# Reordering of the last GLU product's units to mix DMA-made and VectorE-made weight sums, new filler counts for it and for the last keys product, and dropped queueing edges in `fill`

A Trainium2 kernel in Tile, reviewed for correctness before it was run.

## The reference

~~~python
import math, functools
import jax, jax.numpy as jnp
from jax import lax
import numpy as np
D_MODEL = 4096
BATCH = 1
SEQ = 256
DEPTH = 1
CHUNK = 64
LEFT_CHUNKS = 8
BAND = LEFT_CHUNKS + 1
ATT_WIDTH = D_MODEL // 2
CONV_WIDTH = D_MODEL - ATT_WIDTH
N_HEADS = 16
HEAD_DIM = ATT_WIDTH // N_HEADS
MAX_REL = 256
CONV_K = 31
PLE_DIM = 256
EPS = 1e-6
NEG_INF = -1e30
IN_COLS = 4 * ATT_WIDTH + 3 * CONV_WIDTH
kernel_name = "hymba_chunked_attn_conformer_conv_block"
def rms_norm(x, g):
    xf = x.astype(jnp.float32)
    y = xf * lax.rsqrt(jnp.mean(xf * xf, axis=-1, keepdims=True) + EPS)
    return (y * g.astype(jnp.float32)).astype(x.dtype)
def layer_norm(x, g, b):
    xf = x.astype(jnp.float32)
    mu = jnp.mean(xf, axis=-1, keepdims=True)
    xc = xf - mu
    var = jnp.mean(xc * xc, axis=-1, keepdims=True)
    y = xc * lax.rsqrt(var + EPS) * g.astype(jnp.float32) + b.astype(jnp.float32)
    return y.astype(x.dtype)
def rel_bias(table):
    i = np.arange(CHUNK)[:, None, None]
    j = np.arange(BAND)[None, :, None]
    k = np.arange(CHUNK)[None, None, :]
    dist = (LEFT_CHUNKS - j) * CHUNK + i - k
    idx = np.clip(dist, -MAX_REL, MAX_REL) + MAX_REL
    return table[:, idx].astype(jnp.float32)
def chunked_attention(q, k, v, table):
    B, T, H, Dh = q.shape
    NC = T // CHUNK
    qc = (q * (Dh ** -0.5)).reshape(B, NC, CHUNK, H, Dh)
    pad = ((0, 0), (LEFT_CHUNKS * CHUNK, 0), (0, 0), (0, 0))
    kc = jnp.pad(k, pad).reshape(B, NC + LEFT_CHUNKS, CHUNK, H, Dh)
    vc = jnp.pad(v, pad).reshape(B, NC + LEFT_CHUNKS, CHUNK, H, Dh)
    s = jnp.stack(
        [jnp.einsum('bcqhd,bckhd->bhcqk', qc, kc[:, j:j + NC],
                    preferred_element_type=jnp.float32) for j in range(BAND)],
        axis=4)
    s = s + rel_bias(table)[None, :, None]
    valid = (np.arange(NC)[:, None] - LEFT_CHUNKS + np.arange(BAND)[None, :]) >= 0
    s = jnp.where(valid[None, None, :, None, :, None], s, NEG_INF)
    pr = jax.nn.softmax(s.reshape(B, H, NC, CHUNK, BAND * CHUNK), axis=-1)
    pr = pr.reshape(B, H, NC, CHUNK, BAND, CHUNK).astype(v.dtype)
    o = functools.reduce(
        lambda acc, t: acc + t,
        [jnp.einsum('bhcqk,bckhd->bcqhd', pr[:, :, :, :, j], vc[:, j:j + NC]) for j in range(BAND)])
    return o.reshape(B, T, H * Dh)
def conv_module(a, g, w_dw, b_dw, ln_g, ln_b, w_pw, b_pw):
    u = a * jax.nn.sigmoid(g)
    u = jnp.pad(u, ((0, 0), (CONV_K - 1, 0), (0, 0)))
    u = lax.conv_general_dilated(
        u, w_dw[:, None, :], window_strides=(1,), padding='VALID',
        dimension_numbers=('NWC', 'WIO', 'NWC'),
        feature_group_count=CONV_WIDTH) + b_dw
    u = jax.nn.silu(layer_norm(u, ln_g, ln_b))
    return u @ w_pw + b_pw
def setup_inputs(seed: int = 0) -> dict:
    key = jax.random.key(seed)
    ks = jax.random.split(key, 20)
    n = jax.random.normal
    f = jnp.float32
    return {
        "x": n(ks[0], (BATCH, SEQ, D_MODEL), f),
        "p": n(ks[1], (DEPTH, BATCH, SEQ, PLE_DIM), f),
        "norm_in_g": 1.0 + 0.05 * n(ks[2], (DEPTH, D_MODEL), f),
        "w_in": n(ks[3], (DEPTH, D_MODEL, IN_COLS), f) * D_MODEL ** -0.5,
        "rel_table": 0.1 * n(ks[4], (DEPTH, N_HEADS, 2 * MAX_REL + 1), f),
        "w_dw": n(ks[5], (DEPTH, CONV_K, CONV_WIDTH), f) * CONV_K ** -0.5,
        "b_dw": 0.02 * n(ks[6], (DEPTH, CONV_WIDTH), f),
        "conv_ln_g": 1.0 + 0.05 * n(ks[7], (DEPTH, CONV_WIDTH), f),
        "conv_ln_b": 0.02 * n(ks[8], (DEPTH, CONV_WIDTH), f),
        "w_pw": n(ks[9], (DEPTH, CONV_WIDTH, CONV_WIDTH), f) * CONV_WIDTH ** -0.5,
        "b_pw": 0.02 * n(ks[10], (DEPTH, CONV_WIDTH), f),
        "attn_out_g": 1.0 + 0.05 * n(ks[11], (DEPTH, ATT_WIDTH), f),
        "conv_out_g": 1.0 + 0.05 * n(ks[12], (DEPTH, CONV_WIDTH), f),
        "w_out": n(ks[13], (DEPTH, D_MODEL, D_MODEL), f) * D_MODEL ** -0.5,
        "ple_norm_g": 1.0 + 0.05 * n(ks[14], (DEPTH, D_MODEL), f),
        "w_ple_gate": n(ks[15], (DEPTH, D_MODEL, D_MODEL), f) * D_MODEL ** -0.5,
        "b_ple_gate": 0.02 * n(ks[16], (DEPTH, D_MODEL), f),
        "w_ple": n(ks[17], (DEPTH, PLE_DIM, D_MODEL), f) * PLE_DIM ** -0.5,
        "final_g": 1.0 + 0.05 * n(ks[18], (D_MODEL,), f),
    }
def reference(x, p, norm_in_g, w_in, rel_table, w_dw, b_dw, conv_ln_g, conv_ln_b,
              w_pw, b_pw, attn_out_g, conv_out_g, w_out, ple_norm_g, w_ple_gate,
              b_ple_gate, w_ple, final_g):
    B, T, _ = x.shape
    h = x
    for i in range(DEPTH):
        xn = rms_norm(h, norm_in_g[i])
        proj = xn @ w_in[i]
        q, k, v, z_a, a_c, g_c, z_c = jnp.split(
            proj, np.cumsum([ATT_WIDTH] * 4 + [CONV_WIDTH] * 2)[:6].tolist(), axis=-1)
        shp = (B, T, N_HEADS, HEAD_DIM)
        y_a = chunked_attention(q.reshape(shp), k.reshape(shp), v.reshape(shp), rel_table[i])
        y_a = rms_norm(y_a, attn_out_g[i]) * jax.nn.silu(z_a)
        y_c = conv_module(a_c, g_c, w_dw[i], b_dw[i], conv_ln_g[i], conv_ln_b[i], w_pw[i], b_pw[i])
        y_c = rms_norm(y_c, conv_out_g[i]) * jax.nn.silu(z_c)
        h = h + jnp.concatenate([y_a, y_c], axis=-1) @ w_out[i]
        gate = jax.nn.sigmoid(rms_norm(h, ple_norm_g[i]) @ w_ple_gate[i] + b_ple_gate[i])
        h = h + gate * (p[i] @ w_ple[i])
    return rms_norm(h, final_g)
_drawn_inputs = setup_inputs
def setup_inputs(seed=0):
    import zlib
    import numpy as np
    out = dict(_drawn_inputs(seed))
    spreads = {}
    factors = {'b_dw': 3.814,
     'conv_ln_g': 2.827,
     'conv_ln_b': 8.0,
     'b_pw': 5.087,
     'attn_out_g': 3.434,
     'conv_out_g': 3.451,
     'ple_norm_g': 27.21,
     'b_ple_gate': 64.0}
    for name, (base, spread) in spreads.items():
        noise = np.random.default_rng([zlib.crc32(name.encode()), seed]).standard_normal(out[name].shape)
        drawn = base * np.exp(spread * noise) if base else spread * noise
        out[name] = __import__('jax').numpy.asarray(drawn.astype(out[name].dtype))
    for name, factor in factors.items():
        out[name] = (out[name] * factor).astype(out[name].dtype)
    return out
~~~

## The kernel before

This version passed the check below.

Parts that the change does not touch are left out, as marked.

~~~python
from collections import deque
from contextlib import ExitStack, contextmanager
from functools import partial
import concourse.bass as bass
import concourse.tile as tile
from concourse import mybir
from concourse.masks import make_identity
from concourse._compat import with_exitstack
F32 = mybir.dt.float32
F32R = mybir.dt.float32r
AF = mybir.ActivationFunctionType
ALU = mybir.AluOpType
AX = mybir.AxisListType
P = 128
NB = 512
KC = 2
WARM = (5, 3, 2)
EPS = 1e-6
NEG = -1e30
@with_exitstack
def hybrid_block(
    ctx: ExitStack,
# ... lines 23 to 43 left out
):
    nc = tc.nc
    _, T, D = x.shape
    NH = T // P
    AW = attn_out_g.shape[1]
    CW = conv_out_g.shape[1]
    H = rel_table.shape[1]
    HD = AW // H
    TAPS = w_dw.shape[1]
    PAD = TAPS - 1
    PLE = p.shape[3]
    KD = D // P
    KCW = CW // P
    GH = NB // HD
    MAXR = (rel_table.shape[2] - 1) // 2
    assert HD == P and NH == 2
    sides = [tc.nc.default_side, bass.opposite_side(tc.nc.default_side)]
    def pool(name, bufs, stack=ctx, side=0, **kw):
        return stack.enter_context(tc.tile_pool(name=name, bufs=bufs, side=sides[side], **kw))
# ... lines 63 to 73 left out
    def tmp_psum():
        return ps_tmp.tile([P, 512], F32, tag="tmp", name="tmp_ps")
    pin = tc.keep_in_program_order
    gin_rows = spool.tile([KD, P], F32, tag="s", name="gin_rows")
# ... lines 78 to 81 left out
    x_first = act.tile([P, NH, NB], F32, tag="act", name="xin")
    def two_columns(w, kb, col, apart):
        rows = w[kb * P : (kb + 1) * P, :]
        return bass.AP(
            tensor=rows.tensor, offset=rows.offset + col,
            ap=[list(rows.ap[0]), [apart, 2], [1, NB]],
        )
    w_first = [wpool.tile([P, 2, NB], F32, tag="w", name="wt") for _ in range(2)]
    for j, col in enumerate((o_a, o_g)):
        nc.scalar.dma_start(w_first[0][:, j], w_in0[:P, col : col + NB])
    for lo, hi in ((0, P), (P, 2 * P), (2 * P, NB)):
        nc.sync.dma_start(
            x_first[:, :, lo:hi], x[0, :, lo:hi].rearrange("(h q) n -> q h n", q=P)
        )
    pin(nc.sync.dma_start(w_first[1], two_columns(w_in0, 1, o_a, o_g - o_a)))
    idle = spool.tile([P, NB], mybir.dt.bfloat16, tag="pT", name="idle")
    nc.vector.memset(idle, 0.0)
    idle_out = cpool.tile([P, 1], F32, name="idle_out")
    pin(nc.scalar.activation(idle_out, idle[:, :1], AF.Sigmoid))
    idle_ps = tmp_psum()
    def warm(n):
        for _ in range(n):
            pin(nc.tensor.matmul(idle_ps, idle[:, :P], idle, start=True, stop=True))
    warm(WARM[0])
    ident = cpool.tile([P, P], F32, name="ident")
    make_identity(nc, ident)
    mean_w = spool.tile([P, P], F32, name="mean_w", bufs=1)
    nc.gpsimd.memset(mean_w, 1.0 / CW)
    mhalf = cpool.tile([P, NH], F32, name="mhalf")
    nc.gpsimd.memset(mhalf, -0.5)
    def rsqrt(dst, src, n):
        nc.vector.tensor_scalar(dst, src, 1.0 / n, EPS, ALU.mult, ALU.add)
        nc.gpsimd.tensor_tensor(dst, dst, mhalf[:, : dst.shape[1]], ALU.pow)
    gin_ps = tmp_psum()
    pin(nc.tensor.transpose(gin_ps[:, :KD], gin_rows, ident[:KD, :KD]))
    warm(WARM[1])
    g_in = cpool.tile([P, KD], F32, name="g_in")
    pin(nc.vector.tensor_copy(g_in, gin_ps[:, :KD]))
    def big_tile(pool=None):
        return (pool or big).tile([P, 4, 2, T], F32R, tag="big", name="big_t")
    def split_from_psum(dst, i, src, scale):
        hi, lo = dst[:, i, 0, :], dst[:, i, 1, :]
        return (
            nc.scalar.activation(hi, src, AF.Identity, scale=scale),
            nc.vector.scalar_tensor_tensor(
                lo, src, scale, hi.bitcast(F32), ALU.mult, ALU.subtract
            ),
        )
    last_transpose = []
    def transposed(src, blocks, then=lambda ins: None):
        pt = tmp_psum()
        for i, b in enumerate(blocks):
            for h in range(NH):
                last_transpose[:] = [
                    nc.tensor.transpose(
                        pt[:, i * T + h * P : i * T + (h + 1) * P],
                        src[:, h, b] if len(src.shape) == 4 else src[:, h, b * P : (b + 1) * P],
                        ident,
                    )
                ]
                then(*last_transpose)
        return [pt[:, i * T : (i + 1) * T] for i in range(len(blocks))]
    later = deque()
    def fill(n):
        with queued_behind(recent[1:]):
            for _ in range(min(n, len(later))):
                later.popleft()()
    def weight_parts(w, col, k0, kc, tiles=None):
        wt = wpool.tile([P, KC, NB], F32, tag="w", name="wt")
        nc.sync.dma_start(
            wt[:, :kc, :],
            w[k0 * P : (k0 + kc) * P, col : col + NB].rearrange("(k q) n -> q k n", q=P),
        )
        return parts_of(wt, kc, tiles)[0]
    def part_tiles():
        return [wpool.tile([P, KC, NB], F32R, tag=tag, name=tag, bufs=3) for tag in ("wh", "wl")]
    def parts_of(wt, kc, tiles=None):
        if tiles is None:
            tiles = part_tiles()
        wh, wl = tiles
        made = (
            nc.scalar.copy(wh[:, :kc, :], wt[:, :kc, :]),
            nc.vector.tensor_tensor(
                wl[:, :kc, :], wt[:, :kc, :], wh[:, :kc, :].bitcast(F32), ALU.subtract
            ),
        )
        recent[:] = made
        return (wh, wl), made
    recent = []
    @contextmanager
    def queued_behind(made):
        with ExitStack() as queued:
            for ins in made:
                queued.enter_context(tc.issue_after(ins.ins))
            yield
    def accumulate(acc, h, lhs, kb, wh, wl, k, kblocks, then=lambda ins: None):
        t, i = lhs[kb // 4], kb % 4
        xh = t[:, i, 0, h * P : (h + 1) * P]
        xl = t[:, i, 1, h * P : (h + 1) * P]
        for kind in range(3):
            a, b = ((xh, wh), (xl, wh), (xh, wl))[kind]
            then(
                nc.tensor.matmul(
                    acc, a, b[:, k, :],
                    start=kb == 0 and kind == 0, stop=kb == kblocks - 1 and kind == 2,
                )
            )
    def product(w, col, lhs, kblocks, pool=None, tag="acc", fills=2):
        acc = [
            (pool or ps_acc).tile([P, NB], F32, tag=tag, name=f"acc{h}") for h in range(NH)
        ]
        for k0 in range(0, kblocks, KC):
            kc = min(KC, kblocks - k0)
            wh, wl = weight_parts(w, col, k0, kc)
            for k in range(kc):
                for h in range(NH):
                    accumulate(acc[h], h, lhs, k0 + k, wh, wl, k, kblocks)
            fill(fills)
        return acc
    def sum_rows():
        return [spool.tile([P, NB], F32, tag="row", name="comb", bufs=3) for _ in range(2)]
    def combined_parts(dst, at, s, a, a01, a11, g, then=lambda ins: None):
        a00, a10 = a[:, :P], a[:, P:]
        s3, s5, s2, s4 = (s[:, i * P : (i + 1) * P] for i in range(4))
        stt = nc.vector.scalar_tensor_tensor
        then(nc.vector.tensor_tensor(s3, a00, a10, ALU.subtract))
        then(stt(s5, a11, g, a10, ALU.mult, ALU.subtract))
        then(stt(s2, s5, -1.0, a00, ALU.mult, ALU.subtract))
        then(stt(s4, a01, g, s2, ALU.mult, ALU.add))
        def split():
            hi, lo = dst[:, at : at + 2, 0, :], dst[:, at : at + 2, 1, :]
            src = s.rearrange("q (i t) -> q i t", t=T)
            then(nc.scalar.copy(hi, src))
            then(nc.vector.tensor_tensor(lo, src, hi.bitcast(F32), ALU.subtract))
        return split
    def combine(dst, at, pts, g):
        a, s = sum_rows()
        nc.scalar.activation(a[:, :T], pts[0], AF.Identity, scale=g[:, :1])
        combined_parts(dst, at, s, a[:, :T], pts[1][:, :P], pts[1][:, P:], g[:, 1:2])()
    def combine_again(dst, at, t, i, rows, then=lambda ins: None):
        a, s = rows
        then(
            nc.vector.tensor_tensor(
                a.rearrange("q (i t) -> q i t", t=T), t[:, i : i + 2, 0, :].bitcast(F32),
                t[:, i : i + 2, 1, :].bitcast(F32), ALU.add,
            )
        )
        return combined_parts(dst, at, s, a[:, :T], a[:, T : T + P], a[:, T + P :], 1.0, then)
    def comb_tile(combs, n_kept=0):
        if len(combs) < D // NB // 2 - 1 + n_kept:
            combs.append(big_tile(more))
        else:
            combs.append(keep.tile([P, 4, 2, T], F32R, tag="comb", name="comb_t"))
    def operand(src, g, c, tiles, combs, pool=None, combined=True):
        t = big_tile(pool)
        if c % 2 == 0:
            comb_tile(combs)
        for pair in range(2):
            blocks = (2 * pair, 2 * pair + 1)
            pts = transposed(src, blocks)
            for b, pt in zip(blocks, pts):
                split_from_psum(t, b, pt, g[:, b : b + 1])
            if pair == 0 and combined:
                combine(combs[c // 2], 2 * (c % 2), pts, g[:, :2])
        tiles.append(t)
    def pair_parts(src):
        tiles = [upool.tile([P, 2, NB], F32R, tag=tag, name=tag) for tag in ("uh", "ul")]
        return parts_of(src, 2, tiles)[0]
    def units(text):
        return [(int(u.rstrip("*+")), u[-1] if u[-1] in "*+" else "") for u in text.split()]
    dense = units("1 0* 3 2* 5 4* 6* 7 8* 9 10* 11 12* 14* 13 15")
    first = units("0 1 3 5 7 9 11 13 15 2* 8 4* 10 6* 12 14")
    early = units("1 3 5 0+ 7 9 2+ 11 13 4+ 15 8 6+ 10 12 14")
    early_six = units("1 3 5 7 0* 9 2* 11 4* 13 6* 15 8* 10* 12 14")
    early_fills = (5, 6, 1, 5, 6, 1, 5, 6, 1, 5, 6, 1, 2, 5, 5, 4)
    six_fills = (4, 6, 7, 1, 5, 1, 5, 1, 5, 1, 2, 4, 6, 6, 6, 4)
    final = units("1 0* 3 2* 5 4* 6* 7 8* 9 10* 12* 11 13 14 15")
    late = units("1 3 5 7 9 11 13 15 0* 2 4* 6 8* 10* 12 14")
    def mixed_product(
        w, col, lhs, comb, order, on_helpers, ahead=None, fills=(0,), on_begin=None, apart=NB,
        left=(), begin=None,
    ):
        c = [[ps_acc.tile([P, NB], F32, tag="acc", name=f"acc{h}{j}") for j in range(2)] for h in range(NH)]
        helper = {}
        begun, ends = set(), {}
        n_left = len(left) // 2
        for n, (_, seven) in enumerate(order[: len(order) - n_left]):
            for name in ("P1", "P5", "P6", "P7", "P2", "P3", "P4") if seven else ("P2", "P3", "P4", "X"):
                ends[name] = n
        banks = {"P2": c[0][0], "P3": c[0][1], "P4": c[1][0], "X": c[1][1]}
        made, held = [], []
        def add_left(h, js, out=None, cols=slice(None)):
            for m in range(0, len(held), 2):
                for j in js:
                    dst = c[h][j] if out is None else out[:, cols]
                    for i, (kb, (wh, wl)) in enumerate(held[m : m + 2]):
                        xh, xl = block(kb, h)
                        for kind, (a, b) in enumerate(((xh, wh), (xl, wh), (xh, wl))):
                            pin(
                                nc.tensor.matmul(
                                    dst, a, b[:, j, cols],
                                    start=out is not None and m + i + kind == 0,
                                    stop=m + i + 1 == len(held) and kind == 2,
                                )
                            )
        def add(name, x, w2, n, final, kinds=range(3), then=lambda ins: None):
            for kind in kinds:
                a, b = ((x[0], w2[0]), (x[1], w2[0]), (x[0], w2[1]))[kind]
                made.append(
                    nc.tensor.matmul(
                        banks[name], a, b, start=name not in begun,
                        stop=final and ends[name] == n and kind == 2 and not (left and name in "P2 P3 P4"),
                    )
                )
                begun.add(name)
                then(made[-1])
        def block(kb, h):
            t = lhs[kb // 4]
            return [t[:, kb % 4, q, h * P : (h + 1) * P] for q in range(2)]
        def add_plain(n, k, wh, wl, **kw):
            pair = order[n][0]
            for j in range(2):
                for h in range(NH):
                    name = (("P2", "P3"), ("P4", "X"))[h][j]
                    add(name, block(2 * pair + k, h), (wh[:, j], wl[:, j]), n, k == 1, **kw)
        sums = {}
        def sums_ahead(n):
            for m in range(n, min(n + 3, len(order))):
                if order[m][1] != "+" or m in sums:
                    continue
                ua = sums[m] = upool.tile([P, 2, NB], F32, tag="u", name="ua")
                rows = w[2 * order[m][0] * P : (2 * order[m][0] + 1) * P, :]
                step = P * rows.ap[0][0]
                def columns(first, step):
                    return bass.AP(
                        tensor=rows.tensor, offset=rows.offset + first,
                        ap=[list(rows.ap[0]), [step, 2], [1, NB]],
                    )
                nc.sync.dma_start(ua, columns(col + apart, 0))
                nc.gpsimd.dma_start(ua, columns(col, step + apart), accum_op=ALU.add)
        done, after = 0, ExitStack()
        if begin:
            done, behind = begin(add_plain)
            for ins in behind:
                after.enter_context(tc.issue_after(ins.ins))
        last_seven = max((n for n, (_, seven) in enumerate(order) if seven), default=None)
        for n, (pair, seven) in enumerate(order):
            if n < done:
                continue
            if ahead:
                ahead(pair)
            wts = []
            for k in range(2):
                wt = wpool.tile([P, 2, NB], F32, tag="w", name="wt")
                if seven == "+" and k == 0:
                    nc.sync.dma_start(wt[:, 0], w[2 * pair * P : (2 * pair + 1) * P, col : col + NB])
                else:
                    nc.sync.dma_start(wt, two_columns(w, 2 * pair + k, col, apart))
                wts.append(wt)
            sums_ahead(n)
            if n >= len(order) - n_left:
                for k in range(2):
                    tiles = left[2 * (n - len(order) + n_left) + k]
                    held.append((2 * pair + k, parts_of(wts[k], 2, tiles and tiles())[0]))
                fill(fills[n % len(fills)])
                continue
            if not seven:
                for k in range(2):
                    add_plain(n, k, *parts_of(wts[k], 2)[0])
                fill(fills[n % len(fills)])
                continue
            begins = not helper
            if begins:
                for name in ("P1", "P5", "P7", "P6"):
                    helper[name] = ps_tmp.tile([P, NB], F32, tag="tmp", name=f"acc_{name}")
                banks.update(helper)
            w0, w1 = wts
            plus = partial(nc.vector.tensor_tensor, op=ALU.add)
            before = list(recent)
            w0h, w0l = parts_of(w0, 1)[0]
            if seven == "+":
                ua = ub = sums[n]
            else:
                ua = upool.tile([P, 2, NB], F32, tag="u", name="ua")
                plus(ua[:, 0], w0[:, 0], w0[:, 1])
                plus(ua[:, 1], w0[:, 1], w1[:, 1])
            with queued_behind(before if seven == "+" else ()):
                uah, ual = pair_parts(ua)
            (w1h, w1l), latest = parts_of(w1, 2)
            if seven != "+":
                ub = upool.tile([P, 2, NB], F32, tag="u", name="ub")
            plus(ub[:, 0], ua[:, 0], w1[:, 1])
            plus(ub[:, 1], ub[:, 0], w1[:, 0])
            ubh, ubl = pair_parts(ub)
            recent[:] = latest
            first = len(made)
            def s_of(i):
                t, at = comb[pair] if isinstance(comb, dict) else (comb[pair // 4], pair % 4)
                return [t[:, at + i // 2, q, (i % 2) * P : (i % 2 + 1) * P] for q in range(2)]
            k0, k1 = 2 * pair, 2 * pair + 1
            add("P1", block(k0, 0), (w0h[:, 0], w0l[:, 0]), n, True)
            add("P5", s_of(1), (uah[:, 0], ual[:, 0]), n, True)
            add("P7", s_of(0), (uah[:, 1], ual[:, 1]), n, True)
            add("P2", block(k1, 0), (w1h[:, 0], w1l[:, 0]), n, True)
            add("P3", s_of(3), (w1h[:, 1], w1l[:, 1]), n, True)
            add("P6", s_of(2), (ubh[:, 0], ubl[:, 0]), n, True)
            add("P4", block(k1, 1), (ubh[:, 1], ubl[:, 1]), n, True)
            if begins and on_begin:
                on_begin()
            if begins:
                tc.add_manual_dep(
                    made[first].ins, last_transpose[0].ins.name,
                    mybir.DependencyInfo(mybir.DependencyClass.NoSync, mybir.DependencyReason.DATA),
                    reason="transposes before the helpers take their banks",
                )
            if n == last_seven:
                on_helpers(helper)
            fill(fills[n % len(fills)])
        after.close()
        return (c, add_left) if left else c
    tt, stt = nc.vector.tensor_tensor, nc.vector.scalar_tensor_tensor
    QUARTERS = ((0, 0), (1, 0), (0, 1), (1, 1))
    def helper_sums(helper, z):
        nc.scalar.copy(z[1][0], helper["P1"])
        tt(z[1][0], helper["P6"], z[1][0], ALU.add)
        tt(z[0][1], helper["P5"], z[1][0], ALU.add)
        tt(z[1][0], helper["P7"], z[1][0], ALU.add)
        tt(z[1][1], helper["P5"], z[1][0], ALU.add)
    def sum_tiles(**kw):
        kw = kw or dict(tag="stage")
        t = [spool.tile([P, NH, NB], F32, name="z", **kw) for _ in range(2)]
        return t, [[t[j][:, h] for j in range(2)] for h in range(NH)]
    def scaled_pair(w, col, apart, order, r, fills, home={}, **kw):
        t, z = [], []
        def on_helpers(helper):
            for dst, src in zip((t, z), sum_tiles(**home)):
                dst.extend(src)
            nc.scalar.activation(z[0][0], helper["P1"], AF.Identity, scale=r[:, :1])
            helper_sums(helper, z)
            for h, j in QUARTERS[1:]:
                nc.scalar.activation(z[h][j], z[h][j], AF.Identity, scale=r[:, h : h + 1])
        c = mixed_product(w, col, xT, xS, order, on_helpers, fills=fills, apart=apart, **kw)
        for h, j in QUARTERS:
            stt(
                z[h][j], c[h][j], r[:, h : h + 1], z[h][j],
                ALU.mult, ALU.subtract if j else ALU.add,
            )
        return t
    def square_sum(dst, src, scale=1.0):
        junk = spool.tile([P, NB], mybir.dt.bfloat16, tag="junk", name="junk", bufs=1)
        to = junk.rearrange("q (g d) -> q g d", d=src.shape[2]) if len(src.shape) == 3 else junk[:, : src.shape[1]]
        return nc.scalar.activation(to, src, AF.Square, scale=scale, accum_out=dst)
    def rstd_of(partial, n, name):
        r = cpool.tile([P, partial.shape[1]], F32, name=name)
        nc.vector.tensor_reduce(r, partial, AX.X, ALU.add)
        rsqrt(r, r, n)
        return r
    ssq_x = cpool.tile([P, NH, D // NB], F32, name="ssq_x")
    xT = []
    xS = {}
    for c in range(0, 4, 2):
        if c:
            t = upool.tile([P, 4, 2, T], F32R, tag="big", name="big_t", bufs=1)
        else:
            t = keep.tile([P, 4, 2, T], F32R, tag="comb", name="comb_t")
        xS.update({2 * c: (t, 0), 2 * c + 2: (t, 2)})
    r_x = cpool.tile([P, NH], F32, name="r_x")
    def combinations(c, then=lambda ins: None):
        rest = []
        def begin():
            rows = spool.tile([P, 2, NB], F32, tag="stage", name="comb")
# ... lines 453 to 456 left out
    def first_pairs(add):
        xin, weights, made = [x_first], [w_first], {}
        n_x = D // NB
        def load(n):
            weights.append([])
            for k in range(2):
                t = wpool.tile([P, 2, NB], F32, tag="w", name="wt")
                pin(nc.sync.dma_start(t, two_columns(w_in0, 2 * first[n][0] + k, o_a, o_g - o_a)))
                weights[n].append(t)
            if n < n_x:
                t = act.tile([P, NH, NB], F32, tag="act", name="xin")
# ... lines 468 to 470 left out
        def parts(n, k):
            made[n, k], both = parts_of(weights[n][k], 2)
            for ins in both:
                pin(ins)
# ... lines 475 to 508 left out
        for n in range(1, n_x + 1):
# ... lines 510 to 520 left out
            if n > 2:
                sums.popleft()()
            products(n, 0, *split)
            if n < n_x:
# ... lines 525 to 531 left out
        rsqrt(r_x, r_x, D)
        later.extend(combinations(0))
        return n_x + 1, behind
    rows = [(conv_ln_g, KCW), (conv_ln_b, KCW), (b_dw, KCW), (attn_out_g, AW // P),
# ... lines 536 to 538 left out
    prm_rows = spool.tile([n_rows, P], F32, tag="s", name="prm_rows")
    DWC = 4
    DWR = TAPS * KCW // DWC
    dw_rows = spool.tile([DWR, DWC, P], F32, tag="hd", name="dw_rows", bufs=5)
# ... lines 543 to 550 left out
    prm = cpool.tile([P, n_rows], F32, name="prm")
    ln_g, ln_b, bdw, ga, gc, gp = (prm[:, a : a + n] for a, (_, n) in zip(at, rows))
    dw = spool.tile([P, KCW, TAPS], F32, name="dw", bufs=1)
# ... lines 554 to 582 left out
    def more_combinations(pair):
        if pair in (7, 9):
            c = (pair + 1) // 2
            xS[2 * c] = act.tile([P, 2, 2, T], F32R, tag="act", name="comb_x"), 0
            later.extendleft(reversed(combinations(c)))
    def glu_conv(c):
        if c == 0:
# ... lines 590 to 592 left out
        else:
            last = c == CW // NB - 1
            sg, gate = scaled_pair(
                w_in0, o_a + c * NB, o_g - o_a, *((early_six, r_x, six_fills) if last else (early, r_x, early_fills)),
                ahead=more_combinations if last else None,
            )
# ... lines 599 to 601 left out
        uT = spool.tile([P, 4, T], F32, tag="hd", name="uT", bufs=5)
# ... lines 603 to 615 left out
        cv = act.tile([P, 4, T], F32, tag="act", name="cv")
        for i in range(4):
            for k in reversed(range(TAPS)):
                later.append(partial(conv_tap, cv, uT, i, 4 * c + i, k))
        conv.append(cv)
    uS = []
    def layer_norm_swish():
# ... lines 623 to 628 left out
        def stat(key, m, scale=1.0):
            st[key] = cpool.tile([P, T], F32, tag="ln_stat", name=key)
# ... lines 631 to 651 left out
        def variance(s):
# ... lines 653 to 659 left out
            st["r"] = cpool.tile([P, NH], F32, name="r_ln")
# ... lines 661 to 683 left out
        rest = [lambda: None] * 4
        later.extend(partial(total, c) for c in range(n))
        later.append(lambda: mean(st["s"]))
        later.extend(rest)
        for c in range(n):
            later.extend(partial(center, c, i) for i in range(4))
            later.append(partial(square, c))
        later.append(lambda: variance(st["q"]))
        later.extend(rest)
        later.append(lambda: spread(st["s"]))
        later.extend(rest)
        for c in range(n):
            later.extend(partial(swish, c, i) for i in range(4))
        for c in range(n):
            later.extend(partial(split, c, i) for i in range(4))
    y_a = []
    ssq_a = cpool.tile([P, NH, AW // NB], F32, name="ssq_a")
# ... lines 701 to 715 left out
    def attention(g):
        qT, kT, v, bias = qs[g], ks.pop(g), vs.pop(g), biases.pop(g)
        y = qT.rearrange("q g (h d) -> q h g d", h=NH)
        for hd in range(GH):
# ... lines 720 to 722 left out
            s = spool.tile([P, P + T], F32, tag="s", name="s")
            nm = spool.tile([P, NH], F32, tag="nm", name="nm")
            den = spool.tile([P, NH], F32, tag="den", name="den")
# ... lines 726 to 739 left out
                nc.tensor.transpose(pt[:, j * P : (j + 1) * P], s[:, j * P : (j + 1) * P], ident)
            pT = spool.tile([P, 3 * P], F32, tag="pT", name="pT")
            nc.scalar.copy(pT, pt[:, : 3 * P])
            o = tmp_psum()
            vc = slice(hd * HD, (hd + 1) * HD)
            nc.tensor.matmul(o[:, :HD], pT[:, :P], v[:, 0, vc], start=True, stop=True)
            nc.tensor.matmul(o[:, HD : 2 * HD], pT[:, P : 2 * P], v[:, 0, vc], start=True, stop=False)
            nc.tensor.matmul(o[:, HD : 2 * HD], pT[:, 2 * P :], v[:, 1, vc], start=False, stop=True)
            for h in range(NH):
                nc.scalar.activation(
                    y[:, h, hd], o[:, h * HD : (h + 1) * HD], AF.Identity, scale=den[:, h : h + 1]
                )
        for h in range(NH):
            square_sum(ssq_a[:, h, g : g + 1], y[:, h])
        y_a.append(y)
    qs, ks, vs, biases = {}, {}, {}, {}
    def hd_tile(name):
        return spool.tile([P, GH, T], F32, tag="hd", name=name, bufs=5)
    def load_bias(g):
        bias = biases[g] = hd_tile("bias")
        span = 2 * MAXR + 1
        nc.sync.dma_start(
            bias,
            bass.AP(
                tensor=rel_table.tensor,
                offset=rel_table.offset + g * GH * span + MAXR + P - (T - 1),
                ap=[[1, P], [span, GH], [1, T]],
            ),
        )
        nc.gpsimd.memset(bias[: P // 2, :, : P // 2], NEG)
    def keys(g, fills):
        q, k = scaled_pair(w_in0, o_q + g * NB, o_k - o_q, early, r_x, fills)
        qs[g] = act.tile([P, GH, T], F32, tag="act", name="qT")
        to_heads(q, qs[g])
        ks[g] = hd_tile("kT")
        to_heads(k, ks[g])
    def paired_values(g, order, fills, **kw):
        vs[g], vs[g + 1] = scaled_pair(w_in0, o_v + g * NB, NB, order, r_x, fills, **kw)
    def single_values(g):
        accv = product(w_in0, o_v + g * NB, xT, KD)
        vs[g] = spool.tile([P, NH, NB], F32, tag="hd", name="v", bufs=5)
        for h in range(NH):
            nc.scalar.activation(vs[g][:, h, :], accv[h], AF.Identity, scale=r_x[:, h : h + 1])
    n_g = H // GH
    assert n_g == CW // NB == 4
    glu_conv(0)
    glu_conv(1)
    load_bias(0)
    keys(0, early_fills)
    paired_values(0, early, early_fills, home=dict(tag="hd", bufs=5))
    attention(0)
    glu_conv(2)
    load_bias(1)
    keys(1, early_fills)
    attention(1)
    glu_conv(3)
    load_bias(2)
    keys(2, early_fills)
    single_values(2)
    attention(2)
    layer_norm_swish()
    load_bias(3)
    keys(3, (4,))
    first_sums.close()
    more = pool("more", 4)
    single_values(3)
    attention(3)
    r_a = rstd_of(ssq_a, AW, "r_a")
    def broadcast_row(src, n0, n, **kw):
        kw = kw or dict(tag="row", bufs=3)
        t = spool.tile([P, n], F32, name="row", **kw)
        nc.sync.dma_start(
            t, bass.AP(tensor=src.tensor, offset=src.offset + n0, ap=[[0, P], [1, n]])
        )
        return t
    fill(len(later))
    point = units("1 3 4 5 0* 6 2* 7"), units("0 1 2 3 4 5 6 7")
    uC = {}
    for c in range(2):
        uC[2 * c] = act.tile([P, 2, 2, T], F32R, tag="act", name="comb_u"), 0
        scratch = spool.tile([P, 2, NB], F32, tag="stage", name="comb")
        combine_again(*uC[2 * c], uS[c], 0, (scratch[:, 0], scratch[:, 1]))()
    first_scratch.close()
    spool = upool = pool("lpool", 2, side=1)
    y_c = []
    ssq_c = cpool.tile([P, NH, CW // NB], F32, name="ssq_c")
    for c0, order in zip(range(0, CW // NB, 2), point):
        row = broadcast_row(b_pw, c0 * NB, 2 * NB, tag="stage")
        rows = [row[:, j * NB : (j + 1) * NB] for j in range(2)]
        ys, z = [], []
        def y_tiles():
            ys.extend(act.tile([P, NH, NB], F32, tag="act", name="y_c") for _ in range(2))
        def on_helpers(helper):
            y_tiles()
            z.extend([ys[j][:, h, :] for j in range(2)] for h in range(NH))
            tt(z[0][0], helper["P1"], rows[0], ALU.add)
            helper_sums(helper, z)
            for h, j in QUARTERS[1:]:
                tt(z[h][j], z[h][j], rows[j], ALU.subtract if j else ALU.add)
        acc = mixed_product(w_pw[0], c0 * NB, uS, uC, order, on_helpers)
        if not z:
            y_tiles()
        for h, j in QUARTERS:
            y = ys[j][:, h, :]
            if z:
                tt(y, acc[h][j], y, ALU.subtract if j else ALU.add)
            else:
                tt(y, acc[h][j], rows[j], ALU.add)
            square_sum(ssq_c[:, h, c0 + j : c0 + j + 1], y)
        y_c.extend(ys)
    nc.scalar.activation(idle_out, ssq_c[:, 0, 1:2], AF.Silu)
    r_c = rstd_of(ssq_c, CW, "r_c")
    xS = [xS[0][0]]
    for c in range(2, D // NB):
        if c % 2 == 0:
            comb_tile(xS, 1)
        combine_again(xS[c // 2], 2 * (c % 2), xT[c], 0, sum_rows())()
    def gated(ys, c0, col, r_y, order, ahead):
        _, z = sum_tiles()
        def on_helpers(helper):
            nc.scalar.copy(z[0][0], helper["P1"])
            helper_sums(helper, z)
        acc = mixed_product(w_in0, col + c0 * NB, xT, xS, order, on_helpers, ahead=ahead, fills=(2,))
        for h, j in QUARTERS:
            zz, y = z[h][j], ys[c0 + j][:, h]
            tt(zz, acc[h][j], zz, ALU.subtract if j else ALU.add)
            nc.scalar.activation(zz, zz, AF.Silu, scale=r_x[:, h : h + 1])
            if len(y.shape) == 3:
                zz = zz.rearrange("q (g d) -> q g d", d=HD)
            later.append(partial(stt, y, y, r_y[:, h : h + 1], zz, ALU.mult, ALU.mult))
    def before_last(make):
        return lambda pair: make(0) if pair == dense[-1][0] else None
    yT, yS = [], []
    def y_ahead(pair):
        while len(yT) < min(pair // 2 + 2, D // NB):
            c = len(yT)
            if c == D // NB - 2:
                fill(len(later))
            y, g, at = (y_a[c], ga, 4 * c) if c < len(y_a) else (y_c[c - len(y_a)], gc, 4 * (c - len(y_a)))
            operand(
                y, g[:, at : at + 4], c, yT, yS, None if c else more, combined=c < D // NB - 1
            )
        if pair == late[9][0]:
            rest = []
            later.append(
                lambda: rest.append(combine_again(yS[-1], 2, yT[-1], 0, sum_rows()))
            )
            later.append(lambda: rest.pop()())
    for ys, o_z, r_y in ((y_a, o_za, r_a), (y_c, o_zc, r_c)):
        for c0 in range(0, len(ys), 2):
# ... lines 890 to 896 left out
    def embedding():
        pin = spool.tile([P, NH, PLE], F32, tag="row", name="pin", bufs=3)
# ... lines 899 to 902 left out
    def h_ahead(pair):
        while len(hT) < min(pair // 2 + 2, D // NB):
            c = len(hT)
            operand(hs[c], gp[:, 4 * c : 4 * c + 4], c, hT, hS)
            if len(hT) == D // NB:
                embedding()
    ssq_h = cpool.tile([P, NH, D // NB], F32, name="ssq_h")
    for c0 in range(0, D // NB, 2):
        for j in range(2):
            hc = act.tile([P, NH, NB], F32, tag="act", name="hc")
# ... lines 913 to 930 left out
        for h, j in QUARTERS:
            hc = hs[c0 + j][:, h, :]
            tt(hc, acc[h][j], hc, ALU.add)
            later.append(partial(square_sum, ssq_h[:, h, c0 + j : c0 + j + 1], hc))
    fill(len(later))
    r_h = rstd_of(ssq_h, D, "r_h")
    n_f = D // NB
    ssq_f = cpool.tile([P, NH, n_f + 2], F32, name="ssq_f")
    nc.vector.memset(ssq_f[:, :, :1], EPS)
    square_f = partial(square_sum, scale=D ** -0.5)
    def gated_pair(c0, order, ahead):
# ... lines 942 to 964 left out
        for h, j in QUARTERS:
            gt, hc = z[h][j], hs[c0 + j][:, h, :]
            stt(gt, acc[h][j], r_h[:, h : h + 1], gt, ALU.mult, ALU.subtract if j else ALU.add)
            nc.scalar.activation(gt, gt, AF.Sigmoid)
            later.append(partial(tt, gt, pacc[j][h], gt, ALU.mult))
            todo.append(partial(tt, hc, hc, gt, ALU.add))
            todo.append(partial(square_f, ssq_f[:, h, 1 + c0 + j : 2 + c0 + j], hc))
            todo.append(partial(tt, hc, hc, fgs[j], ALU.mult))
        later.extend(todo)
    for c0 in range(0, n_f - 2, 2):
        gated_pair(c0, dense if c0 else late, None if c0 else h_ahead)
# ... lines 976 to 996 left out
    )
    fill(len(later))
    w_p = []
    for j in range(2):
        wt = wpool.tile([P, 2, NB], F32, tag="w", name="wt")
# ... lines 1002 to 1005 left out
    def embedded(h, j):
        pacc = ps_tmp.tile([P, NB], F32, tag="tmp", name="pacc")
# ... lines 1008 to 1021 left out
    end = cpool.tile([P, 2, NH], F32, name="end")
# ... lines 1023 to 1058 left out
    for i, cols in enumerate(halves):
        part = ps_acc.tile([P, NB], F32, tag="acc", name="part")
# ... lines 1061 to 1073 left out
_INS = ['x', 'p', 'norm_in_g', 'w_in', 'rel_table', 'w_dw', 'b_dw', 'conv_ln_g', 'conv_ln_b',
        'w_pw', 'b_pw', 'attn_out_g', 'conv_out_g', 'w_out', 'ple_norm_g', 'w_ple_gate',
        'b_ple_gate', 'w_ple', 'final_g']
_OUTS = [((1, 256, 4096), 'float32')]
def kernel(**inputs):
# ... lines 1079 to 1085 left out
    for name in _INS:
        a = _np.ascontiguousarray(inputs[name])
        arrays[f"in_{name}_dram"] = a
        args.append(nc.dram_tensor(f"in_{name}_dram", a.shape, _mybir.dt.from_np(a.dtype), kind="ExternalInput").ap())
    for i, (shape, dtype) in enumerate(_OUTS):
        dt = _mybir.dt.from_np(_np.dtype(dtype))
        args.append(nc.dram_tensor(f"out_{i}_dram", shape, dt, kind="ExternalOutput").ap())
    with _tile.TileContext(nc) as tc:
        hybrid_block(tc, *args)
    r = _run(nc, [arrays], core_ids=[0])
# ... lines 1096 to 1098 left out
~~~

## The change

The last GLU product (`early_six`) should use the seven-product scheme on six pairs. Half of the weight sums come from accumulating DMAs ("+") and half from VectorE ("*"), so that VectorE carries less of the work. Filler work (convolution taps, layer norm) is spread again by `six_fills` and the new `norm_fills`, with small counts around the heavy units. `fill` no longer queues its instructions behind the last weight split, so the scheduler may place them freely.

~~~diff
--- before.py
+++ after.py
@@ -142,11 +142,10 @@
                 then(*last_transpose)
         return [pt[:, i * T : (i + 1) * T] for i in range(len(blocks))]
     later = deque()
     def fill(n):
-        with queued_behind(recent[1:]):
-            for _ in range(min(n, len(later))):
-                later.popleft()()
+        for _ in range(min(n, len(later))):
+            later.popleft()()
     def weight_parts(w, col, k0, kc, tiles=None):
         wt = wpool.tile([P, KC, NB], F32, tag="w", name="wt")
         nc.sync.dma_start(
             wt[:, :kc, :],
@@ -251,11 +250,12 @@
         return [(int(u.rstrip("*+")), u[-1] if u[-1] in "*+" else "") for u in text.split()]
     dense = units("1 0* 3 2* 5 4* 6* 7 8* 9 10* 11 12* 14* 13 15")
     first = units("0 1 3 5 7 9 11 13 15 2* 8 4* 10 6* 12 14")
     early = units("1 3 5 0+ 7 9 2+ 11 13 4+ 15 8 6+ 10 12 14")
-    early_six = units("1 3 5 7 0* 9 2* 11 4* 13 6* 15 8* 10* 12 14")
+    early_six = units("1 3 5 0+ 7 2* 9 4+ 11 6* 13 8+ 15 10* 12 14")
     early_fills = (5, 6, 1, 5, 6, 1, 5, 6, 1, 5, 6, 1, 2, 5, 5, 4)
-    six_fills = (4, 6, 7, 1, 5, 1, 5, 1, 5, 1, 2, 4, 6, 6, 6, 4)
+    six_fills = (6, 6, 1, 5, 1, 5, 1, 5, 1, 5, 1, 5, 1, 6, 7, 7)
+    norm_fills = (5, 5, 2, 5, 5, 2, 5, 5, 2, 5, 5, 2, 2, 4, 5, 5)
     final = units("1 0* 3 2* 5 4* 6* 7 8* 9 10* 12* 11 13 14 15")
     late = units("1 3 5 7 9 11 13 15 0* 2 4* 6 8* 10* 12 14")
     def mixed_product(
         w, col, lhs, comb, order, on_helpers, ahead=None, fills=(0,), on_begin=None, apart=NB,
@@ -366,15 +366,14 @@
                 plus(ua[:, 0], w0[:, 0], w0[:, 1])
                 plus(ua[:, 1], w0[:, 1], w1[:, 1])
             with queued_behind(before if seven == "+" else ()):
                 uah, ual = pair_parts(ua)
-            (w1h, w1l), latest = parts_of(w1, 2)
+            w1h, w1l = parts_of(w1, 2)[0]
             if seven != "+":
                 ub = upool.tile([P, 2, NB], F32, tag="u", name="ub")
             plus(ub[:, 0], ua[:, 0], w1[:, 1])
             plus(ub[:, 1], ub[:, 0], w1[:, 0])
             ubh, ubl = pair_parts(ub)
-            recent[:] = latest
             first = len(made)
             def s_of(i):
                 t, at = comb[pair] if isinstance(comb, dict) else (comb[pair // 4], pair % 4)
                 return [t[:, at + i // 2, q, (i % 2) * P : (i % 2 + 1) * P] for q in range(2)]
@@ -798,9 +797,9 @@
     single_values(2)
     attention(2)
     layer_norm_swish()
     load_bias(3)
-    keys(3, (4,))
+    keys(3, norm_fills)
     first_sums.close()
     more = pool("more", 4)
     single_values(3)
     attention(3)
~~~

## The check

The check is the build for the chip, then a run in the instruction-level simulator with its race detector on. The run must end, and the outputs must be finite and agree with the reference within bounds. The ways it can end:

A. it passes
B. a data race: two accesses to the same memory (SBUF, PSUM or DRAM) that nothing orders, a PSUM bank conflict among them
C. a semaphore race: a wait that different increments can meet, or an increment or clear that is not ordered with a wait and can change what the wait sees
D. deadlock or hang: instructions wait on each other for ever, whether the build finds the cycle, the simulator stops, or the run times out
E. NaN or inf turns up in an output or on the way
F. wrong values: finite, but they differ from the reference by more than the check allows
G. a read of memory that was never written or still holds another tile's data, or an access out of bounds
H. the build refuses the kernel: no space, an operand or instruction that the hardware rules do not allow, or a check of the builder such as low-precision accumulation
I. the chip stops the program with an error

## The review, before the run

**Slots of tag "u" (most risk).** Three kinds of tile share this tag. A "+" unit takes one tile in `sums_ahead`, up to two units early, and uses it in place (`ua = ub = sums[n]`). A "*" unit takes two, `ua` and `ub`, and both must live together because `plus(ub[:, 0], ua[:, 0], w1[:, 1])` reads `ua` while making the first write of `ub`.

Before the change no order mixed the kinds. `early` has only "+", and `first`, `dense`, `late` and the old `early_six` have only "*". Two slots were enough for each.

The new order by index is 3:`0+`, 5:`2*`, 7:`4+`, 9:`6*`, 11:`8+`, 13:`10*`. At n=5, `sums_ahead(5)` looks at `range(5, 8)`, finds `4+` at 7, and issues the DMA into `sums[7]` before unit 5 writes its own `ua`. First writes in the tag therefore run `sums[7]`, `ua5`, `ub5`. Three tiles must be alive together:

- `sums[7]` stays until unit 7 has split it.
- `ua5` stays until `ub5` has been written from it.
- `ub5` needs a slot of its own.

With two slots `ub5` never gets one. Unit 7 cannot run early to free `sums[7]`, because its `uh`/`ul` tiles come after unit 5's `ubh`/`ubl` in their tags, and those need `ub5`. This is a closed cycle. The same shape returns at n=9 with `sums[11]`.

The pool's count is in a part not shown, and no `tag="u"` call overrides it. The evidence points to two:

- "*" needs at least two, and the pool's `big` tile sets `bufs=1` explicitly.
- `first_sums`, which appears to hold this pool, is closed just before `more = pool("more", 4)`, which takes 4 × 8 KiB = 32 KiB. Two slots each of `u`, `uh` and `ul` at 4 KiB plus one 8 KiB `big` is exactly 32 KiB.
- The later `pool("lpool", 2, side=1)` serves the same tags with two.

Three slots per tag would cost 12 KiB more in a nearly full SBUF.

**Combinations for pairs 8 and 10.** `more_combinations` fires at pair 7 (n=4) and pair 9 (n=6). The fills there are 1, then 5 at n=5 and n=7, so a two-step combination finishes well before `8+` (n=11) and `10*` (n=13). `extendleft` keeps it at the head of the queue. Safe if the hidden helper still has two steps.

**DMA sums.** The plain DMA into `ua` and the GpSimd accumulate touch the same tile, so Tile orders them. The column arithmetic is the one `glu_conv(2)` already uses. `w0[:, 1]` is not loaded in a "+" unit and is not read there, since `parts_of(w0, 1)` takes one column block. Safe.

**PSUM.** Helpers take four `tmp` banks at the first seven and release them after `on_helpers` at `last_seven` (n=13). `add` derives `stop` from `ends`, which is recomputed for the new order. The accumulation flags are right.

**Filler counts.** `six_fills` sums to 63 where it was 64, and `norm_fills` to 64 as `(4,)` over 16 units did. One tap may move later. The layer norm adds 71 items, and its splits are the last 16. They stay beyond `keys(3, norm_fills)`, so none should run before `more` exists. Every queue item still runs by `fill(len(later))`. By count, the layer-norm mean falls inside the helper window in both the old and the new version.

**Dropped edges.** `queued_behind` only added NoSync ordering on an engine. Data dependences remain tracked, so no race opens. `recent` now holds the split of `ub` after a seven, but each "+" follows a plain unit, which sets `recent` again. Safe.

**Numerics.** The same identities and the same hi/lo splits are used. Accumulation order shifts slightly, which is negligible.

Least trust: `sums_ahead` together with a "*" unit in `early_six`.

A 0.24, B 0.01, C 0.01, D 0.68, E 0.01, F 0.02, G 0.01, H 0.02, I 0.00

Forecast: D

## The result

The version deadlocked.

~~~text
DeadlockException: Deadlock detected!
Tile ub_5083 (needed by I-5084, InstTensorTensor from kernel.py::373) is waiting for a slot of tag 'u' of pool 'upool' (bufs=2); all of that tag's slots are held by ua_5065, ua_5072.
Tile wh_5229 (needed by I-5231, InstTensorCopy from kernel.py::162) is waiting for a slot of tag 'wh' (without tag= or offset=, a tile's tag is its name) of pool 'wpool' (bufs=3); all of that tag's slots are held by wh_5122, wh_5138, wh_5213.
Tile wt_5301 (needed by I-5302, InstDMACopy from kernel.py::339) is waiting for a slot of tag 'w' of pool 'wpool' (bufs=5); all of that tag's slots are held by wt_5063, wt_5162, wt_5211, wt_5246, wt_5248.
If the tiles on a line above must be live at the same time, raise bufs= for their tag or give some of them another tag.
  line 1092, in kernel: with _tile.TileContext(nc) as tc:
~~~

## The repair

A later version passed the same check. Against the failing version:

~~~diff
--- before.py
+++ after.py
@@ -356,25 +356,25 @@
                     helper[name] = ps_tmp.tile([P, NB], F32, tag="tmp", name=f"acc_{name}")
                 banks.update(helper)
             w0, w1 = wts
             plus = partial(nc.vector.tensor_tensor, op=ALU.add)
             before = list(recent)
             w0h, w0l = parts_of(w0, 1)[0]
             if seven == "+":
                 ua = ub = sums[n]
             else:
-                ua = upool.tile([P, 2, NB], F32, tag="u", name="ua")
+                ua = ub = upool.tile([P, 2, NB], F32, tag="u", name="ua")
                 plus(ua[:, 0], w0[:, 0], w0[:, 1])
                 plus(ua[:, 1], w0[:, 1], w1[:, 1])
             with queued_behind(before if seven == "+" else ()):
                 uah, ual = pair_parts(ua)
             w1h, w1l = parts_of(w1, 2)[0]
-            if seven != "+":
+            if seven == "*" and not sums:
                 ub = upool.tile([P, 2, NB], F32, tag="u", name="ub")
             plus(ub[:, 0], ua[:, 0], w1[:, 1])
             plus(ub[:, 1], ub[:, 0], w1[:, 0])
             ubh, ubl = pair_parts(ub)
             first = len(made)
             def s_of(i):
                 t, at = comb[pair] if isinstance(comb, dict) else (comb[pair // 4], pair % 4)
                 return [t[:, at + i // 2, q, (i % 2) * P : (i % 2 + 1) * P] for q in range(2)]
             k0, k1 = 2 * pair, 2 * pair + 1
~~~

## Which parts matter

Each of these was run through the same check:

- only the part of the repair at lines 365 to 365 (from `ua = upool.tile([P, 2, NB], F32, tag="u", name="ua")`) of the failing version: deadlocked, as before
- only the part of the repair at lines 371 to 371 (from `if seven != "+":`) of the failing version: deadlocked ("DeadlockException: Deadlock detected! / Tile ua_5072 (needed by I-5073, InstTensorTensor from kernel.py::366) is waiting for a slot of tag 'u' of pool 'upool' (bufs=2); all of that tag's slots are held by ua_4888, ua_5065. / Tile wh_5228 (needed by I-5230, InstTensorCopy from kernel.py::162) is waiting for a slot of tag 'wh' (without tag= or offset=, a tile's tag is its name) of pool 'wpool' (bufs=3); all of that tag's slots are held by wh_5121, wh_5137, wh_5212.")

## Why

**The fault.** Tag "u" of `upool` has two slots, and the new `early_six` needs three live tiles in one unit. By index the order has `0+` at 3, `2*` at 5 and `4+` at 7. `sums_ahead(5)` scans `range(5, 8)`, finds index 7 and starts its DMA sum before unit 5 takes its own tiles.

**Tile numbers, counted from the code of unit 5:**

- `wt_5063` is the second weight tile and 5064 its DMA.
- `ua_5065` is the tile for `sums[7]`; 5066 and 5067 are its two DMAs.
- `parts_of(w0, 1)` takes 5068 to 5071: two tiles and two instructions.
- `ua_5072` is the unit's own `ua`; 5073 and 5074 are the two adds into it.
- `pair_parts(ua)` takes 5075 to 5078, and `parts_of(w1, 2)` takes 5079 to 5082.
- `ub_5083` follows, and I-5084 is line 373, `plus(ub[:, 0], ua[:, 0], w1[:, 1])`.

**The cycle.** In code order the first writes are `ua_5065`, `ua_5072`, `ub_5083`, and the readers of the finished sum in `ua_5065` come later, in unit 7. `ub_5083` waits for one of the two holders.

- `ua_5072` cannot be freed, because the waiting add itself reads it.
- `ua_5065` is freed only after unit 7 has split it and added in place into it. Unit 7's "uh" and "ul" tiles are first written after those for unit 5's `ub`, and these need `ub_5083`.

The "w" line of the message is partly a consequence: `wt_5063` stays held because the stalled add reads `w1`. The "wh" line fits later units queued behind unit 5. Its tile numbers are not traced here.

The orders used before never mixed the kinds. An all-"+" order holds one tile per sum and an all-"*" order holds `ua` and `ub`, so two slots sufficed.

**The repair.** Line 365 becomes `ua = ub = upool.tile(...)`, so a "*" unit can add in place as a "+" unit does. Line 371 becomes `if seven == "*" and not sums:`, so a separate `ub` is taken only in products with no DMA sums. With `sums[3]` recorded from n=1 on, every "*" unit of `early_six` takes one tile, and that plus one sum ahead makes two. This cures the excess demand. The in-place add overwrites `ua` only after `pair_parts(ua)` has read it, an order the framework tracks.

**The parts.** The runs show that neither line is enough alone.

- With line 365 only, the old line 371 still takes a new `ub`, and the build deadlocks as before.
- With line 371 only, unit 5 binds no `ub`, so the Python name keeps its value from unit 3, where `ua = ub = sums[n]`. The add then writes that old sum tile and prolongs its life. This matches the message: `ua_5072` waits at line 366 behind `ua_4888` and `ua_5065`, and `ua_4888` cannot be freed before an add that reads `ua_5072`.

In line 371 the working term is `not sums`; `seven == "*"` selects the same units as `seven != "+"` there.

The changes to `fill` and `recent`, `six_fills` and `norm_fills` remain in the passing version, so they do not by themselves stop the build, and the cycle above does not use them. The new order itself remains too.

**Not settled.** `bufs=3` for the tag, or restoring the old `early_six` alone, was not run. Whether n=9, where `sums[11]` is made ahead, would have stalled the same way was not run either.

## On a chip

The fault cannot reach a chip in this form, because `DeadlockException` is raised on leaving `with _tile.TileContext(nc) as tc:` (line 1092 in the message), before a program is run. With two slots, and with the tag's tiles first written in code order so that the sum for unit 7 comes before unit 5's `ua`, a separate `ub` tile has no free slot. This rests on the tool message and the code.

## The review in hindsight

The review was right on the letter and the mechanism. The deciding step was tracing `sums_ahead(5)` over `range(5, 8)` and listing the first writes as "`sums[7]`, `ua5`, `ub5`". It then asked what each holder needed before it could be freed.

It also closed the obvious escape, that unit 7 might run early, by pointing to the order of the "uh" and "ul" tiles. The slot count was not visible, so it was inferred from the `bufs=1` on the `big` tile, the 32 KiB sum for `more`, and `lpool` having two. The message confirms `bufs=2`.

The review also put aside the dropped edges and the filler counts, and the passing version keeps both. No real flaw shows in the review.

## What to carry to other kernels

When a change mixes two code paths that share a pool tag, count the live tiles per trip for the mixture, including any tile made ahead for a later trip; each path fitting alone does not show that the mixture fits. For each holder, find the instruction that frees it and ask whether that instruction comes after the waiter in code or needs the waiter's result. When a repair makes an assignment conditional, check what the name is bound to on the other branch: a stale binding from an earlier trip can keep an old tile alive, as the run of line 371 alone showed.
